# A change to a kernel

A Trainium2 kernel in raw Bass. Each change is traced through the code before it is run; then its result is given, and at the end why.

## The inputs

From the reference program:

~~~python
D_MODEL = 1024
BATCH = 1
SEQ = 256
DEPTH = 1
PLE_DIM = 256
D_CONF = D_MODEL // 2
D_SC = D_MODEL // 2
N_GROUPS_CONF = 8
N_GROUPS_SC = 8
CONF_KERNEL = 31
SC_KERNEL = 3
FFN_KERNEL = 3
D_FF = 2816
EPS = 1e-6
W_IN_COLS = 2 * D_CONF + 3 * D_SC + 2 * D_MODEL
HEAD_DIM = 64
SWA_Q_HEADS = 8
SWA_KV_HEADS = 2
SWA_GROUP = SWA_Q_HEADS // SWA_KV_HEADS
WINDOW = 128
DIFF_HEADS = 4
DIFF_V_DIM = 2 * HEAD_DIM
SWA_WIDTH = SWA_Q_HEADS * HEAD_DIM
DIFF_WIDTH = DIFF_HEADS * DIFF_V_DIM
MIX_WIDTH = SWA_WIDTH + DIFF_WIDTH
QA_COLS = SWA_Q_HEADS * HEAD_DIM
KA_COLS = SWA_KV_HEADS * HEAD_DIM
VA_COLS = SWA_KV_HEADS * HEAD_DIM
QB_COLS = DIFF_HEADS * 2 * HEAD_DIM
KB_COLS = DIFF_HEADS * 2 * HEAD_DIM
VB_COLS = DIFF_HEADS * DIFF_V_DIM
IN_COLS = QA_COLS + KA_COLS + VA_COLS + QB_COLS + KB_COLS + VB_COLS
Q_BLOCK = 128
D_FF_2 = 4 * D_MODEL
CONV_WIDTH = 3
_drawn_inputs = setup_inputs
def setup_inputs(seed=0):
    out = dict(first_inputs(seed))
    for name, value in second_inputs(seed + 1).items():
        if name != "x":
            out[name + "_2"] = value
    return out
def setup_inputs(seed=0):
    import zlib
    import numpy as np
    out = dict(_drawn_inputs(seed))
    spreads = {}
    factors = {'b_gate': 8.0,
     'ln_a_b': 4.768,
     'conv_f_b': 4.076,
     'g_ple': 5.335,
     'diff_lq1_2': 6.161,
     'diff_lk1_2': 5.218,
     'conv_b_2': 3.421,
     'diff_lq2_2': 64.0,
     'diff_lk2_2': 64.0}
    for name, (base, spread) in spreads.items():
        noise = np.random.default_rng([zlib.crc32(name.encode()), seed]).standard_normal(out[name].shape)
        drawn = base * np.exp(spread * noise) if base else spread * noise
        out[name] = __import__('jax').numpy.asarray(drawn.astype(out[name].dtype))
    for name, factor in factors.items():
        out[name] = (out[name] * factor).astype(out[name].dtype)
    return out
~~~

## The kernel

This version passes the check below. Parts that the changes do not touch are left out, as marked.

~~~python
import math
from contextlib import ExitStack
import numpy as np
import concourse.bass as bass
from concourse import mybir
P = 128
TOK = 256
D = 1024
DC = D // P
D_CONF = D_SC = 512
CK = D_CONF // P
TAPS_A, TAPS_B, TAPS_F = 31, 3, 3
# ... lines 13 to 17 left out
HD = 64
# ... lines 19 to 22 left out
PHASES = [
    ("in", 36, 8), ("b_out", 4, 8), ("ple", 4, 4), ("a_out", 4, 8), ("o", 8, 8),
    ("up", 2 * FC, 8), ("down", 16, 11), ("gate", 8, 8),
    ("in2", 18, 8), ("out2", 8, 8), ("up2", 2 * FC2, 8), ("down2", 32, 8),
]
UNIT0, BLOCKS, UNITS = {}, {}, {}
_n = 0
for _name, _units, _blocks in PHASES:
    UNIT0[_name], BLOCKS[_name], UNITS[_name] = _n, _blocks, _units
    _n += _units
N_UNITS = _n
RING = 4
LEAD = 3
def unit_blocks(u):
    for name, units, blocks in PHASES:
        if UNIT0[name] <= u < UNIT0[name] + units:
# ... lines 39 to 45 stand in the diff
IN2_TILES = [("k_a", 0), ("q_a", 0), ("v_a", 0), ("q_a", 1), ("q_a", 2), ("q_a", 3), ("k_b", 0),
             ("q_b", 0), ("k_b", 1), ("q_b", 1), ("v_b", 0), ("k_b", 2), ("v_b", 1), ("q_b", 2),
             ("k_b", 3), ("v_b", 2), ("q_b", 3), ("v_b", 3)]
COPIED = {tile: n + 1 for n, tile in enumerate(IN2_TILES)}
V_TILES = [tile for tile in IN2_TILES if tile[0][0] == "v"]
LATE_Y = 5
OUT2_BEGUN = 4
def make_steps():
    steps = [dict(unit=u if u < len(IN2_TILES) else None, copies=[], v_trans=None, score=None,
                  trans=None, pv=None, y_sum=None, y_scale=None, y_chunks=[], out2=None)
             for u in range(23)]
    for u, tile in enumerate(IN2_TILES):
        at = max(u, 2)
        steps[at]["copies"].append((tile, u))
        if tile in V_TILES:
            steps[at + 1]["v_trans"] = V_TILES.index(tile)
    for m in range(N_MAPS):
        steps[m + 3]["score"], steps[m + 4]["trans"], steps[m + 5]["pv"] = m, m, m
# ... lines 64 to 70 stand in the diff
            step["out2"] = (n - len(IN2_TILES), there)
        there += len(step["y_chunks"])
    return steps
STEPS = make_steps()
# ... lines 75 to 82 stand in the diff
assert TILE0["in2"] + len(IN2_TILE) == TILE0["out2"]
CHUNK0 = {}
_n = 0
for _name, _chunks in [("h_in", DC), ("s", CK), ("a", CK), ("mix", DC), ("f", FC), ("y", DC), ("f2", FC2)]:
    CHUNK0[_name] = _n
    _n += _chunks
DEFERRED0 = {"in": 0, "up": DC, "gate": 2 * DC, "in2": 3 * DC, "up2": 4 * DC}
IN_DEFERRED = 8
NORMS = ["in", "ln", "up", "gate", "final", "post", "up2", "post2"]
NORM = {name: i for i, name in enumerate(NORMS)}
SQ, ADD = {}, {}
for _name in NORMS:
    for _c in range(CK if _name == "ln" else DC):
# ... lines 96 to 99 left out
SQ_SRC0 = {"up": 0, "gate": DC, "final": 2 * DC, "up2": 3 * DC}
SCALES = {"in": 1, "up": 2, "gate": 3, "final": 4, "up2": 5}
SCALED0 = {"in": 0, "up": IN_DEFERRED, "gate": IN_DEFERRED + 2 * FC,
           "up2": IN_DEFERRED + 2 * FC + DC}
# ... lines 104 to 106 left out
FF_CHUNK0 = {"up": CHUNK0["f"], "up2": CHUNK0["f2"]}
CONV_STEPS = [{5: 1, 6: 2, 7: 3}.get(u, 0) if u < 8 else (2 if u % 3 < 2 else 1) if u < 20 else
              3 if u < 24 else 2 for u in range(36)]
assert sum(CONV_STEPS) >= 2 * TAPS_A
IN_CHUNKS = [[], [0], [1, 2], [3, 4], [5, 6], [7], [], []]
# ... lines 112 to 119 stand in the diff
            ("conv_f_w", FC * TAPS_F), ("conv_f_b", FC), ("g_ple", DC), ("g_final", DC),
            ("attn_pre_g_2", DC), ("swa_out_g_2", 4), ("diff_subln_g_2", 1), ("attn_post_g_2", DC),
            ("ffn_pre_g_2", DC), ("conv_w_2", 2 * FC2 * TAPS_F), ("conv_b_2", 2 * FC2),
# ... lines 123 to 142 left out
def tile_release():
    r = {}
    for i in range(CK):
# ... lines 146 to 149 left out
        r[TILE0["ple"] + i] = ("branch_ready", i + 1)
        r[TILE0["a_out"] + i] = ("mix_step", 4 + i + 1)
    for n in range(2 * DC):
        r[20 + n] = ("gates_ready", n + 1)
    for c in range(DC):
        r[TILE0["o"] + c] = ("sq_src", SQ_SRC0["up"] + c + 1)
        r[TILE0["down"] + c] = ("sq_src", SQ_SRC0["gate"] + c + 1)
        r[TILE0["gate"] + c] = ("pg_ready", c + 1)
        r[TILE0["out2"] + c] = ("branch_ready", 4 + c + 1)
        r[TILE0["down2"] + c] = ("branch_ready", 4 + DC + c + 1)
    for j in range(FC):
        r[TILE0["up"] + 2 * j] = ("taps_done", 2 * j + 2)
        r[TILE0["up"] + 2 * j + 1] = ("src_ready", CHUNK0["f"] + j + 1)
# ... lines 163 to 169 stand in the diff
def build(nc, d):
    f32, f32r = mybir.dt.float32, mybir.dt.float32r
    ALU, ACT, AX = mybir.AluOpType, mybir.ActivationFunctionType, mybir.AxisListType
    ds = bass.ds
    with ExitStack() as ctx:
        sem = lambda name: ctx.enter_context(nc.semaphore(name))
        at = [(nc.sbuf_base + 63) // 32 * 32]
        def sb(name, shape, dt=f32, offset=None):
            size = 4 * math.prod(shape[1:])
            size = (size + 31) // 32 * 32
            if offset is not None:
                return nc.alloc_sbuf_tensor_at(name, shape, dt, offset=offset)
            t = nc.alloc_sbuf_tensor_at(name, shape, dt, offset=at[0])
# ... lines 183 to 194 left out
        tmp = [sb(f"tmp{i}", [P, TOK]) for i in range(4)]
# ... lines 196 to 213 left out
        ev = [sb(f"ev{i}", [P, TOK]) for i in range(4)]
# ... lines 215 to 229 left out
        conv = place("conv", [P, CK, TOK])
# ... lines 231 to 233 left out
        a_hi, a_lo = place("a_hi", [P, CK, TOK], f32r), place("a_lo", [P, CK, TOK], f32r)
# ... lines 235 to 248 left out
        y_hi, y_lo = place("y_hi", [P, DC, TOK], f32r), place("y_lo", [P, DC, TOK], f32r)
# ... lines 250 to 258 left out
        bank = [ctx.enter_context(nc.psum_tensor(f"bank{i}", [P, 512], f32)) for i in range(8)]
        stat, rbc = bank[4], bank[5]
        a_pad = [bank[6], bank[7], bank[4], bank[5]]
# ... lines 262 to 268 stand in the diff
        g_first_in, ident_in, dist_in = sem("g_first_in"), sem("ident_in"), sem("dist_in")
        vec_in, const_in, p_in = sem("vec_in"), sem("const_in"), sem("p_in")
        raw_in = [sem(f"raw_in{i}") for i in range(RING)]
        hi_ready = sem("hi_ready")
        lo_ready = [sem(f"lo_ready{i}") for i in range(RING)]
        unit_done = sem("unit_done")
        src_ready = sem("src_ready")
        op_hi, op_lo = sem("op_hi"), sem("op_lo")
# ... lines 277 to 294 left out
        sig_ready = sem("sig_ready")
        pad_ready = sem("pad_ready")
        conv_step = sem("conv_step")
# ... lines 298 to 303 stand in the diff
        branch_ready = sem("branch_ready")
        tap_ready = sem("tap_ready")
        taps_done = sem("taps_done")
# ... lines 307 to 325 left out
        yT_done = sem("yT_done")
# ... lines 327 to 332 left out
        def _(sp):
# ... lines 334 to 358 left out
            for name, units, _ in PHASES:
# ... lines 360 to 368 left out
                if name == "gate":
                    sp.wait_ge(unit_done, UNIT0["gate"])
# ... lines 371 to 378 left out
        def _(pool):
            nc.gpsimd.memset(minus_half[:], -0.5).then_inc(pool_const, 1)
            pool.wait_ge(pool_const, 1)
            def rest_of_unit(u, it=0, blocks=None):
                if u < N_UNITS and on_pool(u):
                    s, n = slot(u), (blocks or unit_blocks(u)) * P
                    pool.wait_ge(hi_ready, RING * it + (u + 1))
                    nc.gpsimd.tensor_tensor(w_lo[s][:, 0:n], raw[s][:, 0:n],
                                            w_hi[s][:, 0:n].bitcast(f32), ALU.subtract
                                            ).then_inc(lo_ready[s], 1)
            def add_square(name, c):
                if (name, c) not in ADD:
                    return
                n = ADD[name, c]
                pool.wait_ge(sq_ready, SQ[name, c])
                if c > 1:
                    pool.wait_ge(sum_ready, ADD[name, c - 1])
                total = sumsq[:, 1 if name == "final_g" else 0, :]
                nc.gpsimd.tensor_tensor(total, sq[(n - 1) % 4][:], total, ALU.add
                                        ).then_inc(sum_ready, 1)
            steps = [0]
            def small_step():
                steps[0] += 1
                return pow_step, 1
            def after_small():
                pool.wait_ge(pow_step, steps[0])
# ... lines 405 to 408 left out
            for c in range(DC):
                add_square("in", c)
            power("in")
            for u in range(1, UNIT0["b_out"] + 1):
# ... lines 413 to 422 stand in the diff
                add_square("up", c)
            for j in range(RING):
                rest_of_unit(UNIT0["up"] + j + LEAD)
                if j == 0:
                    power("up")
            with pool.Fori(1, FC // 2, 1) as it:
                for j in range(RING):
                    if UNIT0["up"] + j + LEAD < UNIT0["up"] + RING:
                        rest_of_unit(UNIT0["up"] + j + LEAD, it, 8)
                    else:
                        rest_of_unit(UNIT0["up"] + j + LEAD, it, BLOCKS["down"])
            for c in range(DC):
                rest_of_unit(UNIT0["down"] + 2 * c + LEAD)
                rest_of_unit(UNIT0["down"] + 2 * c + 1 + LEAD)
                if c > 0:
# ... lines 438 to 451 stand in the diff
                                    ).then_inc(*small_step())
            after_small()
            nc.gpsimd.tensor_tensor(rstd_sq[:], rstd[:], rstd[:], ALU.mult
                                    ).then_inc(*small_step())
            after_small()
            nc.gpsimd.tensor_tensor(mean_sq[:, 2:4], rstd_sq[:], mean_sq[:, 2:4], ALU.mult
                                    ).then_inc(*small_step())
            after_small()
            nc.gpsimd.tensor_scalar(mean_sq[:, 2:4], mean_sq[:, 2:4], EPS, None, ALU.add
# ... lines 461 to 468 left out
            for n, step in enumerate(STEPS):
# ... lines 470 to 476 left out
                if 3 <= n < 3 + DC:
                    c = n - 3
                    if c == 0:
                        pool.wait_ge(h_lo_ready, DEFERRED0["in2"] + DC)
                        pool.wait_ge(scales_ready, SCALES["final"])
                        pool.wait_ge(vec_in, 16)
                    nc.gpsimd.tensor_scalar(X[:, c, :], X[:, c, :], vcol("g_final", c), None,
                                            ALU.mult).then_inc(x_final, 1)
# ... lines 485 to 519 left out
        def _(act):
            def round_unit(u, it=0, blocks=None):
                s, n = slot(u), (blocks or unit_blocks(u)) * P
                act.wait_ge(raw_in[s], 16 * it + 16 * (u // RING + 1))
                if u >= RING:
                    act.wait_ge(unit_done, RING * it + (u - RING + 1))
                nc.scalar.activation(w_hi[s][:, 0:n], raw[s][:, 0:n], ACT.Copy).then_inc(hi_ready, 1)
            def ahead(u):
                if u + LEAD < N_UNITS:
                    round_unit(u + LEAD)
            def square(name, c, source, scale=1.0):
# ... lines 531 to 539 left out
                nc.scalar.activation(to, source, ACT.Square, scale=scale).then_inc(sq_ready, 1)
            def gained(name, c, gain):
                nc.scalar.activation((h2_hi if name in ("in", "in2") else h_hi)[:, c, :],
                                     X[:, c, :], ACT.Copy, scale=gain).then_inc(h_hi_ready, 1)
# ... lines 544 to 547 left out
            def keep_scales(name, parts=1):
                act.wait_ge(rbc_ready, NORM[name] + 1)
                nc.scalar.activation(scales[:, 0:parts, :].rearrange("p s t -> p (s t)"),
                                     rbc[:, 0:parts * TOK], ACT.Copy).then_inc(scales_ready, 1)
            def round_chunk(n, hi):
                act.wait_ge(src_ready, n + 1)
                nc.scalar.activation(hi, src[n % 2][:], ACT.Copy).then_inc(op_hi, 1)
# ... lines 555 to 580 left out
            for i in range(CK):
                for r in range(3):
                    u = 8 + 3 * i + r
                    ahead(u)
                    if r == 0:
                        act.wait_ge(unit_done, u + 1)
# ... lines 587 to 592 left out
            for n in range(2 * DC):
                u = 20 + n
                ahead(u)
                if n == 1:
                    round_chunk(CHUNK0["s"] + CK - 1, s_hi[:, CK - 1, :])
                act.wait_ge(unit_done, u + 1)
                g, c, b = (gate_b, n, DC + n) if n < DC else (gate_a, n - DC, n - DC)
                nc.scalar.activation(g[:, c, :], bank[slot(u)][:, 0:TOK], ACT.Sigmoid,
                                     bias=vcol("b_gate", b)).then_inc(gates_ready, 1)
            for i in range(4):
                ahead(UNIT0["b_out"] + i)
                if i == 0:
                    for c in range(CK):
                        act.wait_ge(ln_step, c + 1)
                        square("ln", c, conv[:, c, :])
            def keep_embedding(i):
                act.wait_ge(unit_done, UNIT0["ple"] + i + 1)
# ... lines 610 to 637 stand in the diff
                    round_chunk(CHUNK0["mix"] + c, h2_hi[:, c, :])
            for c in range(DC):
                ahead(UNIT0["o"] + c)
                gained_and_squared("up", "up", c, vcol("g_ffn", c))
            def round_hidden(n0, j, q):
                act.wait_ge(src_ready, j + (n0 + 1))
                nc.scalar.activation(f_hi[:, ds(j, 1), :], src[q][:], ACT.Copy).then_inc(op_hi, 1)
            def gelu(name, j, q, per_pair):
                act.wait_ge(taps_done, 2 * per_pair * j + (TAPS_DONE0[name] + 2))
                nc.scalar.activation(ev[q][:], cg[q][:], ACT.Gelu_apprx_tanh).then_inc(gelu_ready, 1)
            def feed_forward(name, it, value_conv, w, b, first=False, last_blocks=None):
                base, t0, n0 = UNIT0[name], TILE0[name], FF_CHUNK0[name]
                per_pair = 2 if value_conv else 1
                for n in range(RING):
# ... lines 652 to 660 left out
                    if r == 0 or value_conv:
                        act.wait_ge(scaled, RING * it + (SCALED0[name] + n + 1))
                        col = per_pair * j + r
                        nc.scalar.activation((cg if r == 0 else cv)[q][:],
                                             bank[slot(t0 + n)][:, 0:TOK], ACT.Identity,
                                             bias=vcol(b, col), scale=vcol(w, 3 * col + 2)
# ... lines 667 to 674 left out
            for n in range(DC):
# ... lines 676 to 678 left out
                ahead(UNIT0["down"] + 2 * n + 1)
                if n == 0:
                    round_hidden(CHUNK0["f"], FC - 1, 1)
                if n > 0:
                    gained_and_squared("gate", "gate", n - 1, vcol("g_ple", n - 1))
            gained_and_squared("gate", "gate", DC - 1, vcol("g_ple", DC - 1))
            def final_chunk(c):
                gained_and_squared("final", "in2", c, gg[:, c:c + 1])
                square("final_g", c, X[:, c, :], vcol("g_final", c))
            act.wait_ge(gg_ready, 1)
            for c in range(DC):
# ... lines 690 to 705 stand in the diff
                to = v_a[:] if kind == "v_a" else v_b[:, :, P * h:P * (h + 1)]
                nc.scalar.activation(to, bank[slot(IN2_TILE["v_T", i])][:, 0:TOK].rearrange(
                    "p (b n) -> p b n", b=2), ACT.Copy).then_inc(v_ready, 1)
            def exps(m):
# ... lines 710 to 713 left out
                for b, (lo, hi) in enumerate(((0, P), (P, 3 * P))):
                    nc.scalar.activation(prob[m % 2][:, lo:hi], score[m % 2][:, lo:hi], ACT.Exp,
                                         bias=neg_max[:, m, b:b + 1],
                                         accum_out=row_sum[:, m, b:b + 1]).then_inc(exp_done, 1)
                if kind == "swa":
                    nc.scalar.activation(sink_exp[:, m, :], neg_max[:, m, :], ACT.Exp,
                                         bias=sinks[:, h:h + 1]).then_inc(sink_done, 1)
# ... lines 721 to 753 left out
            def keep_branch(name, norm, c, unit, gain):
                act.wait_ge(unit_done, unit + 1)
# ... lines 756 to 782 left out
        def _(dve):
            def rest_of_unit(u, it=0, blocks=None):
                if on_pool(u):
                    return
                s, n = slot(u), (blocks or unit_blocks(u)) * P
                dve.wait_ge(hi_ready, RING * it + (u + 1))
                nc.vector.tensor_tensor(w_lo[s][:, 0:n], raw[s][:, 0:n],
                                        w_hi[s][:, 0:n].bitcast(f32), ALU.subtract
                                        ).then_inc(lo_ready[s], 1)
            def ahead(u):
                if u + LEAD < N_UNITS:
                    rest_of_unit(u + LEAD)
# ... lines 795 to 800 left out
            def mean_square(name):
                dve.wait_ge(stat_ready, NORM[name] + 1)
                if name == "final":
                    nc.vector.tensor_copy(mean_sq[:, 2:4], stat[:, 2:4])
                nc.vector.tensor_scalar(mean_sq[:, 0:2], stat[:, 0:2], EPS, None, ALU.add
                                        ).then_inc(ms_ready, 1)
            def scale_tile(name, n, t, u, it=0):
                dve.wait_ge(unit_done, RING * it + (u + 1))
# ... lines 809 to 811 left out
                nc.vector.tensor_tensor(tile, tile, scales[:, 0, :], ALU.mult).then_inc(scaled, 1)
# ... lines 813 to 815 left out
            def rest_of_chunk(n, hi, lo):
                dve.wait_ge(op_hi, n + 1)
                nc.vector.tensor_tensor(lo, src[n % 2][:], hi.bitcast(f32), ALU.subtract
                                        ).then_inc(op_lo, 1)
# ... lines 820 to 855 left out
            for u in range(IN_DEFERRED):
# ... lines 857 to 862 left out
                for c in IN_CHUNKS[u]:
                    n = CHUNK0["h_in"] + c
                    src_free(n)
                    nc.vector.scalar_tensor_tensor(src[n % 2][:], X[:, c, :], g_first[:, c:c + 1],
                                                   scales[:, 0, :], ALU.mult, ALU.mult
                                                   ).then_inc(src_ready, 1)
# ... lines 869 to 889 left out
            for c in range(2):
                dve.wait_ge(p_hi_ready, c + 1)
                nc.vector.tensor_tensor(p_lo[:, c, :], p_raw[:, c, :], p_hi[:, c, :].bitcast(f32),
                                        ALU.subtract).then_inc(p_lo_ready, 1)
            for i in range(CK):
                for r in range(3):
# ... lines 896 to 899 left out
                    if r == 1:
                        dve.wait_ge(sig_ready, CK + i + 1)
                        dve.wait_ge(unit_done, u + 1)
                        nc.vector.tensor_tensor(cv_pad[:, i, TAPS_B - 1:], bank[slot(u)][:, 0:TOK],
                                                ev[i][:], ALU.mult).then_inc(pad_ready, 1)
                    conv_beside(u)
                    if r == 2:
                        n, sc = CHUNK0["s"] + i, sconv[:, i % 2, :]
                        dve.wait_ge(pad_ready, CK + i + 1)
# ... lines 909 to 911 left out
                        for tap in (0, 1):
                            dve.wait_ge(sconv_step, 3 * i + 1 + tap)
                            nc.vector.scalar_tensor_tensor(sc, cv_pad[:, i, tap:tap + TOK],
                                                           vcol("conv_b_w", 3 * i + tap), sc,
                                                           ALU.mult, ALU.add).then_inc(sconv_step, 1)
                        dve.wait_ge(sconv_step, 3 * i + 3)
                        dve.wait_ge(unit_done, u + 1)
                        src_free(n)
                        nc.vector.tensor_tensor(src[n % 2][:], bank[slot(u)][:, 0:TOK], sc, ALU.mult
                                                ).then_inc(src_ready, 1)
            for n in range(2 * DC):
                ahead(20 + n)
# ... lines 924 to 964 stand in the diff
                dve.wait_ge(unit_done, u + 1)
                dve.wait_ge(gates_ready, 2 * DC)
                nc.vector.tensor_tensor(gate_a[:, 2 * i:2 * i + 2, :],
                                        bank[slot(TILE0["a_out"] + i)][:],
                                        gate_a[:, 2 * i:2 * i + 2, :], ALU.mult
                                        ).then_inc(mix_step, 1)
                dve.wait_ge(mix_step, 4 + i + 1)
                for c in (2 * i, 2 * i + 1):
                    n = CHUNK0["mix"] + c
                    src_free(n)
                    nc.vector.tensor_tensor(src[n % 2][:], gate_a[:, c, :], mix[:, c, :], ALU.add
                                            ).then_inc(src_ready, 1)
# ... lines 977 to 995 left out
            def tap(name, k, tile, c, source, col, w):
# ... lines 997 to 1000 left out
                nc.vector.scalar_tensor_tensor(c[:, k:TOK], source[:, 0:TOK - k],
                                               vcol(w, 3 * col + (2 - k)), c[:, k:TOK],
                                               ALU.mult, ALU.add).then_inc(taps_done, 1)
            def value_tap(name, k, j, q, w):
                tap(name, k, 2 * j + 1, cv[q], bank[slot(TILE0[name] + 2 * q + 1)], 2 * j + 1, w)
            def multiply(name, j, q, value_conv):
# ... lines 1007 to 1014 left out
                nc.vector.tensor_tensor(src[q][:], value, ev[q][:], ALU.mult
                                        ).then_inc(src_ready, 1)
# ... lines 1017 to 1048 left out
            for c in range(DC):
                u = UNIT0["down"] + 2 * c
                ahead(u)
                if c == 0:
                    rest_of_hidden(CHUNK0["f"], FC - 2, 0)
                    multiply("up", FC - 1, 1, False)
                ahead(u + 1)
                if c == 0:
                    rest_of_hidden(CHUNK0["f"], FC - 1, 1)
                add_to_x("gate", c, bank[slot(TILE0["down"] + c)][:, 0:TOK], (unit_done, u + 2))
                if c > 0:
                    gained_rest("gate", c - 1, vcol("g_ple", c - 1))
            gained_rest("gate", DC - 1, vcol("g_ple", DC - 1))
# ... lines 1062 to 1067 stand in the diff
                if c > 0:
                    dve.wait_ge(pg_ready, c)
                    nc.vector.tensor_tensor(tmp[(c - 1) % 4][:], ev[(c - 1) % 4][:],
                                            branch[:, c - 1, :], ALU.mult).then_inc(res_step, 1)
                if c > 1:
# ... lines 1073 to 1081 stand in the diff
                dve.wait_ge(unit_done, UNIT0["in2"] + unit + 1)
                dve.wait_ge(scales_ready, SCALES["final"])
                scale = HD ** -0.5 if kind[0] == "q" else 1.0
                v = V_TILES.index(tile) if tile in V_TILES else 0
# ... lines 1086 to 1089 left out
                nc.vector.scalar_tensor_tensor(to, source[:, 0:TOK], scale, scales[:, 0, :],
                                               ALU.mult, ALU.mult).then_inc(copied, 1)
            def biased_max(m):
# ... lines 1093 to 1099 left out
                nc.vector.scalar_tensor_tensor(score[m % 2][:], dist[:, 0 if kind == "swa" else 1, :],
                                               -slope, score_ps[m % 2][:, 0:3 * P],
                                               ALU.mult, ALU.add).then_inc(bias_done, 1)
# ... lines 1103 to 1107 left out
                if kind == "swa":
                    nc.vector.tensor_scalar(neg_max[:, m, :], row_max[:, m, :], sinks[:, h:h + 1],
                                            -1.0, ALU.max, ALU.mult).then_inc(negmax_done, 1)
# ... lines 1111 to 1113 left out
            def denominators(m):
# ... lines 1115 to 1118 left out
                if kind == "swa":
                    dve.wait_ge(sink_done, m + 1)
                    nc.vector.tensor_tensor(denom[:, m, :], row_sum[:, m, :], sink_exp[:, m, :],
                                            ALU.add).then_inc(den_done, 1)
# ... lines 1123 to 1125 left out
                if kind == "diff" and part == 1:
                    dve.wait_ge(den_done, n + 1)
                    dve.wait_ge(lam_step, 3)
                    nc.vector.tensor_scalar(rden[:, m, :], rden[:, m, :], neg_lam[:, 0:1], None,
                                            ALU.mult).then_inc(den_done, 1)
            def scaled_output(m):
# ... lines 1132 to 1134 left out
                for b in range(2):
# ... lines 1136 to 1140 left out
                    else:
# ... lines 1142 to 1145 left out
                        else:
                            dve.wait_ge(y_done, 2 * m)
                            nc.vector.scalar_tensor_tensor(y, pv, rden[:, m, b:b + 1], y, ALU.mult,
                                                           ALU.add).then_inc(y_done, 1)
            def y_mean_square(i):
                dve.wait_ge(y_ss_done, 2 * (i + 1))
                nc.vector.tensor_scalar(y_ms[:, i, :], y_ss[:, i, :], 1.0 / (512 if i == 0 else P),
                                        EPS, ALU.mult, ALU.add).then_inc(y_ms_done, 1)
            def y_scaled(i):
                dve.wait_ge(y_rstd_done, i + 1)
                for b in range(2):
                    y = y_a[:, b, :] if i == 0 else y_b[:, b, P * (i - 1):P * i]
                    nc.vector.tensor_scalar(y, y, y_rstd[:, i, b:b + 1], None, ALU.mult
# ... lines 1159 to 1165 stand in the diff
                    nc.vector.tensor_scalar(src[n % 2][:], source, vcol("swa_out_g_2", c), None,
                                            ALU.mult).then_inc(src_ready, 1)
                else:
                    nc.vector.tensor_scalar(src[n % 2][:], source, vcol("diff_subln_g_2", 0),
# ... lines 1170 to 1181 stand in the diff
                    ahead(UNIT0["in2"] + n)
                if n == 0:
                    dve.wait_ge(lam_exp, 1)
                    nc.vector.scalar_tensor_tensor(neg_lam[:], lexp[:, 1:2], LAMBDA_INIT,
                                                   lexp[:, 0:1], ALU.subtract, ALU.subtract
                                                   ).then_inc(lam_step, 1)
                if n == 1:
# ... lines 1189 to 1198 stand in the diff
                    y_scaled(step["y_scale"])
                if 3 <= n <= len(IN2_TILES):
                    ahead(UNIT0["in2"] + n)
            def scale_branch(c):
                nc.vector.tensor_tensor(tmp[c % 4][:], branch[:, c, :], rbc[:, 0:TOK], ALU.mult
                                        ).then_inc(res_step, 1)
            for c in range(1, DC):
                ahead(UNIT0["out2"] + c)
            mean_square("post")
# ... lines 1208 to 1249 left out
        sems = dict(pad_ready=pad_ready, sig_ready=sig_ready, src_ready=src_ready,
# ... lines 1251 to 1254 left out
        def _(pe):
# ... lines 1256 to 1259 left out
            def unit_here(u, it=0):
                pe.wait_ge(lo_ready[slot(u)], it + (u // RING + 1))
# ... lines 1262 to 1276 left out
            def mean_squares(name):
                col = ones_over[:, 0:1] if name == "ln" else ones_over[:, P:P + 1]
                parts = ["final", "final_g"] if name == "final" else [name]
                chunks = CK if name == "ln" else DC
                pe.wait_ge(sum_ready, ADD[parts[-1], chunks - 2])
                pe.wait_ge(sq_ready, SQ[parts[-1], chunks - 1])
                for n in range(len(parts)):
                    for b in range(2):
                        for k, part in enumerate((sumsq, last_sq)):
                            last = nc.tensor.matmul(stat[:, 2 * n + b:2 * n + b + 1],
                                                    part[:, n, b * P:(b + 1) * P], col,
                                                    start=k == 0, stop=k == 1)
                last.then_inc(stat_ready, 1)
            def broadcast_rsqrt(name):
                pe.wait_ge(rstd_ready, NORM[name] + 1)
                for n, values in enumerate([rstd_in2, rstd] if name == "final" else [rstd]):
                    for b in range(2):
                        last = nc.tensor.transpose(
                            rbc[:, (2 * n + b) * P:(2 * n + b + 1) * P],
                            values[:, b:b + 1].broadcast_to([P, P]), ident[:])
                last.then_inc(rbc_ready, 1)
# ... lines 1298 to 1300 left out
            def plain_units(name, count, hi, lo, ready, norm=None):
                for i in range(count):
# ... lines 1303 to 1305 left out
                    products(bank[slot(t)][:, 0:TOK], slot(u), 0, range(DC), hi, lo, True, True,
                             ready if i == 0 else None).then_inc(unit_done, 1)
# ... lines 1308 to 1311 left out
            for u in range(24):
# ... lines 1313 to 1317 left out
                products(bank[slot(u)][:, 0:TOK], slot(u), 0, range(DC), h2_hi if early else h_hi,
                         h2_lo if early else h_lo, True, True, ready).then_inc(unit_done, 1)
# ... lines 1320 to 1325 left out
            with pe.Fori(0, 3, 1) as it:
                for n in range(RING):
                    unit_here(24 + n, it)
                    bank_free(24 + n, it, RING)
                    products(bank[slot(24 + n)][:, 0:TOK], slot(24 + n), 0, range(DC), h_hi, h_lo,
                             True, True).then_inc(unit_done, 1)
            def paired_units(name, i, k, hi, lo, ready):
# ... lines 1333 to 1335 left out
                for half in range(2):
                    last = products(bank[slot(t)][:, half * TOK:(half + 1) * TOK], slot(u), half * k,
                                    range(k), hi, lo, True, True,
                                    ready if i == 0 and half == 0 else None)
                last.then_inc(unit_done, 1)
            for i in range(4):
                paired_units("b_out", i, CK, s_hi, s_lo, chunk_ready("s"))
                if i == 0:
                    for c in range(CK):
                        if c == 0:
                            pe.wait_ge(conv_step, 4 * TAPS_A)
# ... lines 1347 to 1355 stand in the diff
                paired_units("a_out", i, CK, a_hi, a_lo, chunk_ready("a"))
            plain_units("o", DC, h2_hi, h2_lo, chunk_ready("mix"))
            def up_units(name, it, first=False):
                per_it = {"up": (4, 2), "up2": (8, 8)}[name]
                for n in range(RING):
                    u, t = UNIT0[name] + n, TILE0[name] + n
# ... lines 1362 to 1364 left out
                    else:
                        bank_free(t + RING, it - 1, per_it[n % 2])
                    products(bank[slot(t)][:, 0:TOK], slot(u), 0, range(DC), h_hi, h_lo, True, True,
                             deferred_ready(name) if first and n == 0 else None
                             ).then_inc(unit_done, 1)
# ... lines 1370 to 1376 left out
            def down_tile(name, i, t, it, per_tile, ready=None):
                k = BLOCKS[name]
                for r in range(per_tile):
# ... lines 1380 to 1386 left out
                    products(bank[slot(t)][:, 0:TOK], slot(u), 0, range(k * r, k * r + k),
                             f_hi, f_lo, r == 0, r == per_tile - 1, ready).then_inc(unit_done, 1)
# ... lines 1389 to 1391 left out
            def project(u):
                t = IN2_TILE[IN2_TILES[u]]
                unit_here(UNIT0["in2"] + u)
                bank_free(t)
                products(bank[slot(t)][:, 0:TOK], slot(UNIT0["in2"] + u), 0, range(DC), h2_hi, h2_lo,
                         True, True, deferred_ready("in2") if u == 0 else None).then_inc(unit_done, 1)
# ... lines 1398 to 1428 left out
            def value_product(m):
# ... lines 1430 to 1438 left out
                pt = prob_T[m % 2]
                nc.tensor.matmul(pv_ps[:, 0:width], pt[:, 0:P], v[:, 0, cols], start=True, stop=True)
                nc.tensor.matmul(pv_ps[:, width:2 * width], pt[:, P:2 * P], v[:, 0, cols],
                                 start=True, stop=False)
# ... lines 1443 to 1450 stand in the diff
                    pe.wait_ge(src_ready, CHUNK0["y"] + c - 1)
                pe.wait_ge(y_norm, 2 if c < 4 else 2 * (c - 3) + 2)
                for b in range(2):
                    y = (y_a if c < 4 else y_b)[:, b, (c % 4) * P:(c % 4 + 1) * P]
                    last = nc.tensor.transpose(y_tile(c)[:, b * P:(b + 1) * P], y, ident[:])
                last.then_inc(yT_done, 1)
            def out2_part(i, first, end):
                u, t = UNIT0["out2"] + i, TILE0["out2"] + i
# ... lines 1459 to 1461 left out
                last = products(bank[slot(t)][:, 0:TOK], slot(u), first, range(first, end),
                                y_hi, y_lo, first == 0, end == DC, chunk_ready("y"))
                if end == DC:
                    last.then_inc(unit_done, 1)
            for n, step in enumerate(STEPS):
                if n >= len(IN2_TILES) and step["out2"] is not None:
                    i, chunks = step["out2"]
                    out2_part(i, 0, chunks)
                if n == len(STEPS) - 1:
# ... lines 1471 to 1480 stand in the diff
                    broadcast_rsqrt("final")
                if step["pv"] is not None:
                    value_product(step["pv"])
                if step["v_trans"] is not None:
                    transpose_v(step["v_trans"])
                if step["trans"] is not None:
                    transposes(step["trans"])
                if step["score"] is not None:
# ... lines 1489 to 1562 left out
~~~

## The check

Each version is built for the chip and then run in the instruction-level simulator with its race detector on. The run must end, and the outputs must be finite and agree with the reference within bounds. A version can fail by a data race, a semaphore race, a deadlock, NaN or inf, wrong values, a read of memory that it has not written, or a refusal by the build. The simulator fills memory that was never written with NaN and refuses most reads of bytes that still belong to an earlier tile.

## Change 1, to the kernel above

~~~diff
--- before.py
+++ after.py
@@ -39,7 +39,7 @@
             return blocks
 TILE0 = {"in": 0, "b_out": 36, "ple": 40, "a_out": 44, "o": 48, "up": 56, "down": 100,
          "gate": 108, "in2": 116}
-TILE0["out2"] = TILE0["in2"] + 18 + 5 + 5
+TILE0["out2"] = TILE0["in2"] + 18 + 5 + 3
 TILE0["up2"] = TILE0["out2"] + 8
 TILE0["down2"] = TILE0["up2"] + 2 * FC2
 N_MAPS = 16
@@ -64,7 +64,9 @@
     for i in range(5):
         at = (7 if i == 0 else 7 + 2 * i) + 5
         steps[at]["y_sum"], steps[at + 1]["y_scale"] = i, i
-        steps[at + 2]["y_chunks"] = [0, 1, 2, 3] if i == 0 else [3 + i]
+        steps[at + 2]["y_chunks"] = [0, 1] if i == 0 else [3 + i]
+        if i == 0:
+            steps[at + 3]["y_chunks"] = [2, 3]
     there = 0
     for n, step in enumerate(steps):
         if 0 <= n - len(IN2_TILES) < OUT2_BEGUN:
@@ -75,8 +77,8 @@
 BEGUN_WITH = [step["out2"][1] for step in STEPS if step["out2"]]
 IN2_TILE = {}
 for _step in STEPS:
-    _tiles = [("y", _c) for _c in _step["y_chunks"] if _c < LATE_Y]
-    _tiles += [IN2_TILES[_step["unit"]]] if _step["unit"] is not None else []
+    _tiles = [IN2_TILES[_step["unit"]]] if _step["unit"] is not None else []
+    _tiles += [("y", _c) for _c in _step["y_chunks"][:1] if _c < LATE_Y]
     _tiles += [("v_T", _step["v_trans"])] if _step["v_trans"] is not None else []
     for _tile in _tiles:
         IN2_TILE[_tile] = TILE0["in2"] + len(IN2_TILE)
@@ -112,8 +114,12 @@
 def on_pool(u):
     if UNIT0["in2"] <= u < UNIT0["out2"]:
         return u % 2 == 1
+    if u < UNIT0["b_out"]:
+        return 4 <= u and (u % 2 == 1 or u % RING == 0 and u > IN_DEFERRED)
     if u < UNIT0["up"]:
-        return 4 <= u and (u % 2 == 1 or u == UNIT0["a_out"])
+        return u % 2 == 1 or u == UNIT0["a_out"]
+    if UNIT0["gate"] <= u < UNIT0["in2"]:
+        return u % 2 == 1
     return u % RING == 3
 VEC_COLS = [("g_mix", DC), ("b_gate", 2 * DC), ("conv_a_w", CK * TAPS_A), ("conv_a_b", CK),
             ("ln_a_g", CK), ("ln_a_b", CK), ("conv_b_w", CK * TAPS_B), ("g_ffn", DC),
@@ -163,7 +169,7 @@
     for t in range(2 * FC2):
         r[TILE0["up2"] + t] = ("taps_done", TAPS_DONE0["up2"] + 2 * t + 2)
     for tile, t in IN2_TILE.items():
-        r[t] = ("src_ready", CHUNK0["y"] + tile[1] + 1) if tile[0] == "y" else \
+        r[t] = ("src_ready", CHUNK0["y"] + tile[1] + (2 if tile[1] < 4 else 1)) if tile[0] == "y" else \
             ("v_ready", tile[1] + 1) if tile[0] == "v_T" else ("copied", COPIED[tile])
     return r
 RELEASE = tile_release()
@@ -262,7 +268,10 @@
         late_y = [bank[6], bank[7]]
         score_ps, probT_ps, pv_ps = [bank[6], bank[7]], bank[4], bank[5]
         def y_tile(c):
-            return (bank[IN2_TILE["y", c] % RING] if c < LATE_Y else late_y[(c - LATE_Y) % 2])[:, 0:TOK]
+            if c >= LATE_Y:
+                return late_y[(c - LATE_Y) % 2][:, 0:TOK]
+            half = c % 2 if c < 4 else 0
+            return bank[IN2_TILE["y", c - half] % RING][:, half * TOK:(half + 1) * TOK]
         def vcol(name, i):
             return vec[:, ds(COL[name] + i, 1)]
         x_in = [sem(f"x_in{i}") for i in range(4)]
@@ -298,6 +307,7 @@
         sconv_step = sem("sconv_step")
         gates_ready = sem("gates_ready")
         mix_step = sem("mix_step")
+        affine_done = sem("affine_done")
         mean_ready = sem("mean_ready")
         ln_step = sem("ln_step")
         silu_ready = sem("silu_ready")
@@ -413,10 +423,9 @@
                 rest_of_unit(u + LEAD)
             for c in range(CK):
                 add_square("ln", c)
-            for u in (1, 2):
-                rest_of_unit(UNIT0["b_out"] + u + LEAD)
+            rest_of_unit(UNIT0["b_out"] + 1 + LEAD)
             power("ln")
-            for u in range(UNIT0["b_out"] + 3, UNIT0["o"]):
+            for u in range(UNIT0["b_out"] + 2, UNIT0["o"]):
                 rest_of_unit(u + LEAD)
             for c in range(DC):
                 rest_of_unit(UNIT0["o"] + c + LEAD)
@@ -438,14 +447,14 @@
                     add_square("gate", c - 1)
             add_square("gate", DC - 1)
             for c in range(DC):
-                rest_of_unit(UNIT0["gate"] + c + LEAD)
-                if c == 0:
+                if c < DC - 1:
+                    rest_of_unit(UNIT0["gate"] + c + LEAD)
+                if c == 1:
                     power("gate")
-                else:
+                if c > 0:
                     add_square("final", c - 1)
                     add_square("final_g", c - 1)
-            add_square("final", DC - 1)
-            add_square("final_g", DC - 1)
+            rest_of_unit(UNIT0["gate"] + DC - 1 + LEAD)
             rest_of_unit(UNIT0["in2"] + LEAD)
             pool.wait_ge(ms_ready, NORM["final"] + 1)
             nc.gpsimd.tensor_tensor(rstd[:], mean_sq[:, 0:2], minus_half[:, 0:2], ALU.pow
@@ -610,28 +619,26 @@
                 nc.scalar.activation(branch[:, 2 * i:2 * i + 2, :].rearrange("p c t -> p (c t)"),
                                      bank[slot(TILE0["ple"] + i)][:], ACT.Copy
                                      ).then_inc(branch_ready, 1)
-            def affine(c):
+            def silu_sigmoid(c):
                 act.wait_ge(ln_step, CK + c + 1)
-                gain, bias = vcol("ln_a_g", c), vcol("ln_a_b", c)
-                nc.scalar.activation(ev[c][:], conv[:, c, :], ACT.Sigmoid, bias=bias, scale=gain)
-                nc.scalar.activation(tmp[c][:], conv[:, c, :], ACT.Identity, bias=bias, scale=gain
+                nc.scalar.activation(ev[c][:], conv[:, c, :], ACT.Sigmoid,
+                                     bias=vcol("ln_a_b", c), scale=vcol("ln_a_g", c)
                                      ).then_inc(silu_ready, 1)
+            def round_a(c):
+                round_chunk(CHUNK0["a"] + c, a_hi[:, c, :])
+            silu_sigmoid(0)
+            silu_sigmoid(1)
+            round_a(0)
             ahead(UNIT0["ple"])
-            affine(0)
+            silu_sigmoid(2)
+            round_a(1)
+            silu_sigmoid(3)
+            round_a(2)
             keep_embedding(0)
-            ahead(UNIT0["ple"] + 1)
-            affine(1)
-            round_chunk(CHUNK0["a"], a_hi[:, 0, :])
-            keep_embedding(1)
-            affine(2)
-            round_chunk(CHUNK0["a"] + 1, a_hi[:, 1, :])
-            affine(3)
-            round_chunk(CHUNK0["a"] + 2, a_hi[:, 2, :])
-            ahead(UNIT0["ple"] + 2)
-            round_chunk(CHUNK0["a"] + 3, a_hi[:, 3, :])
-            keep_embedding(2)
-            ahead(UNIT0["ple"] + 3)
-            keep_embedding(3)
+            round_a(3)
+            for i in range(1, 4):
+                ahead(UNIT0["ple"] + i)
+                keep_embedding(i)
             for i in range(4):
                 ahead(UNIT0["a_out"] + i)
                 for c in (2 * i, 2 * i + 1):
@@ -690,16 +697,19 @@
                 u = UNIT0["gate"] + c
                 if c == 0:
                     ahead(u)
+                    ahead(u + 1)
                     keep_scales("gate")
                 act.wait_ge(scaled, SCALED0["gate"] + c + 1)
                 if c >= 4:
                     act.wait_ge(res_step, c - 4 + 1)
                 nc.scalar.activation(ev[c % 4][:], bank[slot(TILE0["gate"] + c)][:, 0:TOK],
                                      ACT.Sigmoid).then_inc(pg_ready, 1)
+                if 1 < c < DC - 1:
+                    ahead(u)
                 if c > 0:
-                    ahead(u)
                     final_chunk(c - 1)
             final_chunk(DC - 1)
+            ahead(UNIT0["gate"] + DC - 1)
             def copy_v(i):
                 kind, h = V_TILES[i]
                 act.wait_ge(vT_done, i + 1)
@@ -924,41 +934,60 @@
                 if n == 1:
                     rest_of_chunk(CHUNK0["s"] + CK - 1, s_hi[:, CK - 1, :], s_lo[:, CK - 1, :])
                 conv_beside(20 + n)
-            for i in range(4):
-                u = UNIT0["b_out"] + i
-                ahead(u)
-                dve.wait_ge(unit_done, u + 1)
+            def gate_branch(i):
+                dve.wait_ge(unit_done, UNIT0["b_out"] + i + 1)
                 dve.wait_ge(gates_ready, DC)
                 nc.vector.tensor_tensor(mix[:, 2 * i:2 * i + 2, :],
                                         bank[slot(TILE0["b_out"] + i)][:],
                                         gate_b[:, 2 * i:2 * i + 2, :], ALU.mult
                                         ).then_inc(mix_step, 1)
-                if i == 0:
-                    dve.wait_ge(mean_ready, 1)
-                    for c in range(CK):
-                        nc.vector.tensor_tensor(conv[:, c, :], conv[:, c, :], rbc[:, 0:TOK],
-                                                ALU.subtract).then_inc(ln_step, 1)
-                if i == 2:
-                    mean_square("ln")
-            ahead(UNIT0["ple"])
+            ahead(UNIT0["b_out"])
+            gate_branch(0)
+            dve.wait_ge(mean_ready, 1)
+            for c in range(CK):
+                nc.vector.tensor_tensor(conv[:, c, :], conv[:, c, :], rbc[:, 0:TOK],
+                                        ALU.subtract).then_inc(ln_step, 1)
+            ahead(UNIT0["b_out"] + 1)
+            gate_branch(1)
+            mean_square("ln")
+            ahead(UNIT0["b_out"] + 2)
+            gate_branch(2)
+            ahead(UNIT0["b_out"] + 3)
             dve.wait_ge(rbc_ready, NORM["ln"] + 1)
+            def scale_chunk(c):
+                nc.vector.tensor_tensor(conv[:, c, :], conv[:, c, :], rbc[:, 0:TOK], ALU.mult
+                                        ).then_inc(ln_step, 1)
+            def affine(c):
+                dve.wait_ge(ln_step, CK + c + 1)
+                nc.vector.tensor_scalar(tmp[c][:], conv[:, c, :], vcol("ln_a_g", c),
+                                        vcol("ln_a_b", c), ALU.mult, ALU.add).then_inc(affine_done, 1)
             def silu_chunk(c):
                 n = CHUNK0["a"] + c
                 dve.wait_ge(silu_ready, c + 1)
+                dve.wait_ge(affine_done, c + 1)
                 src_free(n)
                 nc.vector.tensor_tensor(src[n % 2][:], tmp[c][:], ev[c][:], ALU.mult
                                         ).then_inc(src_ready, 1)
-            for c in range(CK):
-                nc.vector.tensor_tensor(conv[:, c, :], conv[:, c, :], rbc[:, 0:TOK], ALU.mult
-                                        ).then_inc(ln_step, 1)
-                if c > 0:
-                    silu_chunk(c - 1)
-                if c > 1:
-                    rest_of_chunk(CHUNK0["a"] + c - 2, a_hi[:, c - 2, :], a_lo[:, c - 2, :])
-            silu_chunk(CK - 1)
-            for c in (CK - 2, CK - 1):
+            def rest_a(c):
                 rest_of_chunk(CHUNK0["a"] + c, a_hi[:, c, :], a_lo[:, c, :])
-            for i in range(1, 4):
+            scale_chunk(0)
+            scale_chunk(1)
+            affine(0)
+            silu_chunk(0)
+            affine(1)
+            silu_chunk(1)
+            scale_chunk(2)
+            rest_a(0)
+            affine(2)
+            scale_chunk(3)
+            silu_chunk(2)
+            rest_a(1)
+            affine(3)
+            gate_branch(3)
+            silu_chunk(3)
+            rest_a(2)
+            rest_a(3)
+            for i in range(4):
                 ahead(UNIT0["ple"] + i)
             for i in range(4):
                 u = UNIT0["a_out"] + i
@@ -1062,6 +1091,7 @@
             for c in range(DC + 1):
                 if c == 0:
                     ahead(UNIT0["gate"])
+                    ahead(UNIT0["gate"] + 1)
                     mean_square("gate")
                 if c < DC:
                     scale_tile("gate", c, TILE0["gate"] + c, UNIT0["gate"] + c)
@@ -1073,9 +1103,10 @@
                     gained_rest("in2", c - 2, gg[:, c - 2:c - 1])
                 if c > 0:
                     add_to_x("final", c - 1, tmp[(c - 1) % 4][:], (res_step, c))
-                if 0 < c < DC:
+                if 1 < c < DC - 1:
                     ahead(UNIT0["gate"] + c)
             gained_rest("in2", DC - 1, gg[:, DC - 1:DC])
+            ahead(UNIT0["gate"] + DC - 1)
             def copy_out(tile, unit):
                 kind, i = tile
                 source = bank[slot(IN2_TILE[tile])]
@@ -1159,7 +1190,7 @@
                                             ).then_inc(y_norm, 1)
             def y_gained(c):
                 n = CHUNK0["y"] + c
-                dve.wait_ge(yT_done, c + 1)
+                dve.wait_ge(yT_done, (c // 2 * 2 + 2) if c < 4 else c + 1)
                 src_free(n)
                 source = y_tile(c)
                 if c < 4:
@@ -1170,12 +1201,6 @@
                                             1.0 - LAMBDA_INIT, ALU.mult, ALU.mult
                                             ).then_inc(src_ready, 1)
             for n, step in enumerate(STEPS):
-                for k, c in enumerate(step["y_chunks"]):
-                    y_gained(c)
-                    if k > 0:
-                        rest_of_chunk(CHUNK0["y"] + c - 1, y_hi[:, c - 1, :], y_lo[:, c - 1, :])
-                if step["y_chunks"]:
-                    rest_of_chunk(CHUNK0["y"] + c, y_hi[:, c, :], y_lo[:, c, :])
                 if step["y_scale"] is not None:
                     y_mean_square(step["y_scale"])
                 if n < 3:
@@ -1189,10 +1214,14 @@
                     mean_square("final")
                 for tile, unit in step["copies"]:
                     copy_out(tile, unit)
+                for c in step["y_chunks"]:
+                    y_gained(c)
                 if step["trans"] is not None:
                     denominators(step["trans"])
                 if step["pv"] is not None:
                     scaled_output(step["pv"])
+                for c in step["y_chunks"]:
+                    rest_of_chunk(CHUNK0["y"] + c, y_hi[:, c, :], y_lo[:, c, :])
                 if step["score"] is not None:
                     biased_max(step["score"])
                 if step["y_scale"] is not None:
@@ -1347,9 +1376,10 @@
                         last = nc.tensor.matmul(rbc[:, 0:TOK], ones_over[:, 0:P], conv[:, c, :],
                                                 start=c == 0, stop=c == CK - 1)
                     last.then_inc(mean_ready, 1)
+                if i == 1:
+                    mean_squares("ln")
                 if i == 2:
-                    mean_squares("ln")
-            broadcast_rsqrt("ln")
+                    broadcast_rsqrt("ln")
             for i in range(4):
                 paired_units("ple", i, 2, p_hi, p_lo, lambda k: (p_lo_ready, k + 1))
             for i in range(4):
@@ -1443,8 +1473,10 @@
                 nc.tensor.matmul(pv_ps[:, width:2 * width], pt[:, 2 * P:3 * P], v[:, 1, cols],
                                  start=False, stop=True).then_inc(pv_done, 1)
             def y_transposes(c):
-                if c < LATE_Y:
+                if ("y", c) in IN2_TILE:
                     bank_free(IN2_TILE["y", c])
+                elif c < LATE_Y:
+                    pass
                 elif c < LATE_Y + 2:
                     pe.wait_ge(bias_done, N_MAPS - 1 + c - LATE_Y)
                 else:
@@ -1471,10 +1503,10 @@
                     for i, chunks in enumerate(BEGUN_WITH):
                         if chunks < DC - 1:
                             out2_part(i, chunks, DC - 1)
+                if step["unit"] is not None:
+                    project(step["unit"])
                 for c in step["y_chunks"]:
                     y_transposes(c)
-                if step["unit"] is not None:
-                    project(step["unit"])
                 if n == 1:
                     mean_squares("final")
                 if n == 2:
~~~

### Trace

**Step 1. Hunks.**
1. `TILE0["out2"]` drops by 2 (y tiles 5 → 3).
2. `y_chunks` for i = 0 split: [0,1] at step 14, [2,3] at step 15.
3. `IN2_TILE`: unit tile first, then one y tile per step.
4. `on_pool`: more "in" units and odd "gate" units go to Pool (`w_lo`, `lo_ready`).
5. `RELEASE` of a y tile: `src_ready` +2 for chunks below 4.
6. `y_tile`: two chunks share a bank.
7. New semaphore `affine_done`.
8. Pool: `power("ln")` one unit earlier.
9. Pool gate loop: `power("gate")` at c = 1, last unit after the loop, two trailing `add_square` removed.
10. ACT: affine leaves ACT; ple section reordered.
11. ACT gate loop: `ahead` order.
12. DVE: `gate_branch`, `affine` (`tmp`, `conv`), silu order.
13, 14. DVE gate loop: `ahead` order.
15. `y_gained` waits on `yT_done` per pair.
16, 17. DVE: `y_gained`, `rest_of_chunk` moved within the step.
18. PE: `mean_squares("ln")` at i = 1, `broadcast_rsqrt("ln")` at i = 2.
19. `y_transposes`: no `bank_free` for chunks 1, 3.
20. PE: `project` before `y_transposes`.

**Step 2. Tile numbers.** Step i = 1 has at = 14, so its chunk 4 lands on step 16; chunks 5, 6, 7 on steps 18, 20, 22. Step 15 is not overwritten. y tiles: 0, 2, 4, so 18 + 5 + 3 = 26 and the assert holds; `out2` = 142, bank 2.
v_T steps: 3, 11, 13, 16; v_b3 is unit 17, giving step 18. Tiles: units 0–3 are 116–119, vT0 120, units 4–11 121–128, vT1 129, u12 130, u13 131, vT2 132, u14 133, y0 134, u15 135, y2 136, u16 137, y4 138, vT3 139, u17 140, vT4 141. Banks mod 4: y0 bank 2, y2 bank 0, y4 bank 2.

**Step 3. Shared y banks.** Does DVE read half 0 while PE writes half 1? The Trainium skill, "PSUM — Partial Sum Buffer", says two engines in one bank and quadrant collide even at disjoint columns. `y_gained(0)` waits `yT_done >= 0//2*2+2 = 2`, and chunks 2, 3 wait for 4: both transposes are done. Release: tile 134 needs `src_ready >= y+2`, tile 136 `y+4`, tile 138 `y+5`; each covers its last reader. Tile 138 reuses bank 2 after release 134, tile 140 bank 0 after release 136. The body of `bank_free` is left out.

**Step 4. Cycles in STEPS.** PE step 14: project(14) (tile 133, needs vT1 copied), y0 needs `copied` of u12 and `y_norm >= 2` (DVE step 13). DVE step 14: `copy_out`, then `y_gained(0)`, `y_gained(1)`; PE supplies both. Step 16: y4 needs `src_ready y+2` (step 14) and `y_norm >= 4` (step 15); vT3 (139) needs u15 copied; no wait points forward. Two chunks per step use `src[0]`, `src[1]`; their `rest_of_chunk` follow in the same step, before the next pair's `src_free`. ACT's step loop (721–753) is left out. `out2` starts with `there` = 5, 6, 6, 7, as before.

**Step 5. `on_pool`.** Pool calls for units 4..39 through `range(1, 37)` with LEAD 3; 40 (b_out+1+3), then 41..50. New Pool units 12, 16, …, 32 lie in that range, and DVE's `rest_of_unit` returns on them. UNIT0: b_out 36, ple 40, a_out 44, o 48, up 56, down 100, gate 116, in2 124. Pool's down loop reaches 117 and 118; 117 is now Pool's. Gate loop: 119..125, then 126, 127. DVE calls 119, 120, then c = 2..6 gives 121..125, then 126. ACT the same: 119, 120, 121..125, 126. Each unit is covered once, in order. The `Fori` ranges keep `u % RING == 3`. Pool's wait for hi of unit 39 comes before `add_square("ln")`; ACT's `ahead(36)` precedes the squares.

**Step 6. Removed `add_square("final", 7)`.** `mean_squares` waits `ADD[…, chunks-2]` and reads the last square from `last_sq`; `add_square` returns when the key is absent, which fits a no-op for c = 7. The ADD lines are left out.

**Step 7. LN section order.**
PE: u36, mean, u37, `mean_squares("ln")`, u38, broadcast, u39, u40.
Pool: adds, unit 40 (even, skipped), `power("ln")`, 41, 43, 44.
DVE: gate_branch(0), subtracts, ahead(37) → unit 40 needs hi 41: ACT `ahead(37)` needs `unit_done 37`, met. `mean_square("ln")`, then ahead(38), ahead(39): unit 41 skipped; unit 42 needs hi 43, ACT needs `unit_done >= 39` (u38), met before the broadcast.
`rbc` overwrite: broadcast ← `rstd_ready` ← `ms_ready` ← `stat_ready` ← squares ← `ln_step` 1..4, so the subtracts' reads of `rbc` are complete. `stat` is bank 4 and read only after `stat_ready`.
`scale_chunk` rewrites `conv` after `rbc_ready`, which follows all four ACT squares. No cycle appears.

**Step 8. Silu chain.** ACT sigmoid(c) needs `ln_step 5+c`; DVE issues scale 0, 1 first. round_a(0) needs silu(0) ← sigmoid(0), `affine_done 1`. ACT `ahead(40)` needs `unit_done 40` (u39, tile 39, released by a gates count). sigmoid(2) ← scale(2), issued after silu(1), which needs sigmoid(1), affine(1) and `src_free`. silu(2) needs `src` freed by rest_a(0), issued earlier. keep_embedding(0) needs u40: tile 40 reuses bank 0 after `mix_step 1`. round_a(3) follows; DVE gate_branch(3) needs u39. Tile 43 waits on gate_branch(3). `mix_step` 1..4 still counts in order 0..3.
`affine` reads `conv` after `ln_step`, writes `tmp[c]`; `silu_chunk` has the added `affine_done` wait for the same-engine read. Both pointer scalars are fp32 columns of `vec`, one dtype as "VectorE: DVE Perf Modes" requires. Does an earlier use of `tmp[c]` remain open? None is printed; any such use precedes the `ln_step` chain that the old ACT write also relied on, and `affine` waits on the same count.
DVE's deferred unit 46 (ahead(43)) needs hi 47 ← `unit_done 43`; ACT ahead(43) follows keep_embedding(2). a_out's wait for `w_lo` of 44, 45 is met by Pool.

**Step 9. Gate loop.** ACT ahead(117) rounds unit 120, needing `unit_done >= 117`, unit 116. PE's `norm` handling (1308–1311) is left out; DVE's ahead(116), ahead(117) now precede `mean_square("gate")`. Unit 116 needs deferred h chunks and its weights, all issued before. Pool: c = 0 unit 119, c = 1 unit 120 skipped, `power("gate")`. `add_square("final", 0)` overwrites nothing before `ms_ready` of gate, since power precedes it. Pool c = 2 waits hi of 121: ACT issues it after sigmoid 2, needing `unit_done 118`. ACT `final_chunk(c)` square slots wait on Pool's adds, which trail: final_chunk(1) follows ahead(118), and Pool adds chunk 1 after unit 121. At c = 6 unit 125 needs `unit_done 122`, available. Unit 126 needs `unit_done 123`; PE unit 123's weights came at c = 4. The chain ends cleanly.

**Step 10. Weighing.** No fault was followed to a failure. The riskiest new access is the DVE read of a shared y bank, closed by `dve.wait_ge(yT_done, (c // 2 * 2 + 2) if c < 4 else c + 1)` and the +2 release. Remaining risk lies in the left-out ACT step loop and `norm` lines. The version is forecast to pass.

Verdict before the run: it passes the check (chance of passing: 72 in 100).

### Result

The version passed the check.

## Why change 1 passed

A near version failed with a data race:

~~~text
PsumBankConflict: PSUM bank conflict (core 0): DVE READ(bank2) and the earlier PE WRITE(bank2) both use PSUM bank 2, partitions 0-31, and nothing orders them: the earlier instruction is PE instruction #3561 and engine DVE is only synchronized with PE instructions through #3559.
Prior Instruction I-6892 :  PE Matmult out=[dt.float32@bank2_set+384:[[512, 128], [1, 128]]] in=[dt.float32@ident_82_set:[[128, 128], [1, 128]], dt.float32@y_a_134_set+640:[[1024, 128], [1, 128]]] start_tensor_calc=True stop_tensor_calc=True is_transpose=True tile_size=(128, 128) tile_position=(0, 0)  update:S[yT_done]++1
[cut]
~~~

From that version to this one:

~~~diff
--- before.py
+++ after.py
@@ -1191,5 +1191,5 @@
             def y_gained(c):
                 n = CHUNK0["y"] + c
-                dve.wait_ge(yT_done, c + 1)
+                dve.wait_ge(yT_done, (c // 2 * 2 + 2) if c < 4 else c + 1)
                 src_free(n)
                 source = y_tile(c)
~~~

The riskiest place is the shared y bank. `y_tile` now puts chunks 0 and 1 in the two halves of one tile; `IN2_TILE["y", 0]` is 134, so bank 2. PE transposes chunk 0, increments `yT_done`, then writes chunk 1 into the same bank. The Trainium skill, "PSUM — Partial Sum Buffer", gives the rule: two engines must not use one bank and quadrant at once, even at disjoint columns. On the chip this raises a collision error and reads can be wrong.

The line `dve.wait_ge(yT_done, (c // 2 * 2 + 2) if c < 4 else c + 1)` holds chunks 0 and 1 until the count is 2, and chunks 2 and 3 until it is 4.

The near version waited for `c + 1`, which sufficed while each chunk had its own bank. The message names the write: `bank2_set+384` (256 + 128) from `y_a_134_set+640` (512 + 128), chunk 1's second transpose, #3561. DVE was synchronized only through #3559, likely chunk 0's last transpose, and the read is `y_gained(0)`: of the reads under the changed line, it alone reads bank 2 on a count (1) below the count (2) that this write gives. Chunks 2 and 3 in bank 0 have the same exposure (not run).

The trace in hindsight. Step 3 decided it: tile 134, bank 2 and the counts 2 and 4 recount correctly, and bank 2 matches the near run's message.

Step 9 is false in one link: "Unit 126 needs `unit_done 123`; PE unit 123's weights came at c = 4". Count 123 is reached by unit 122, whose weights come at c = 3; the conclusion holds.

Steps 3 (`bank_free`), 4 (ACT's step loop), 6 (the ADD table), 8 (release of tile 36, dtype of `vec`, earlier uses of `tmp`) and 9 (`norm` handling) rested on left-out lines. The pass settles these for the simulator: no deadlock, race or wrong value.

To carry over. When a change packs two TensorE outputs into one PSUM bank and quadrant, check that the reader of either half is ordered with TensorE's write of the other half, as here by waiting for the last write to that bank, and that the bank's release counts the last reader of both halves.
